# A change to a kernel

A Trainium2 kernel in Tile. Each change is traced through the code before it is run; then its result is given, and at the end why.

## The inputs

From the reference program:

~~~python
D_MODEL = 1024
BATCH = 1
SEQ = 1024
DEPTH = 1
N_MIXERS = 4
QBLOCK = 128
NORM_EPS = 1e-6
NEG_BIG = -1e30
F32 = jnp.float32
DA_HEADS = 8
DA_HEAD_DIM = 64
DA_IN_WIDTH = 3 * DA_HEADS * 2 * DA_HEAD_DIM
NSA_HEADS = 16
NSA_KV_GROUPS = 2
NSA_HEAD_DIM = 64
NSA_QBLOCK = 64
CMP_BLOCK = 32
CMP_STRIDE = 16
CMP_HIDDEN = 256
SEL_BLOCK = 64
N_SELECT = 8
WINDOW = 512
NSA_IN_WIDTH = NSA_HEADS * NSA_HEAD_DIM + 6 * NSA_KV_GROUPS * NSA_HEAD_DIM + 3 * NSA_HEADS
GDN_HEADS = 8
GDN_HEAD_DIM = 128
GDN_CHUNK = 64
GDN_IN_WIDTH = 4 * GDN_HEADS * GDN_HEAD_DIM + 2 * GDN_HEADS
CONV_WIDTH = 4
LRU_WIDTH = D_MODEL
LRU_BLOCKS = 4
LRU_C = 8.0
N_GROUPS = 4
EXPERTS_PER_GROUP = 4
N_EXPERTS = N_GROUPS * EXPERTS_PER_GROUP
TOP_K_IN_GROUP = 2
D_EXPERT = 512
kernel_name = 'hybrid_interleaved_diffattn_nsa_gdn_rglru_hmoe'
~~~

The reference program's inputs, by name, type and shape:

~~~text
x: float32 [1, 1024, 1024]
norm_mix: float32 [1, 1024]
norm_ffn: float32 [1, 1024]
da_w_in: float32 [1, 1024, 3072]
da_q_norm: float32 [1, 64]
da_k_norm: float32 [1, 64]
da_lambda_q1: float32 [1, 64]
da_lambda_k1: float32 [1, 64]
da_lambda_q2: float32 [1, 64]
da_lambda_k2: float32 [1, 64]
da_subln: float32 [1, 128]
da_w_out: float32 [1, 1024, 1024]
nsa_w_in: float32 [0, 1024, 1840]
nsa_q_norm: float32 [0, 64]
nsa_k_norm: float32 [0, 3, 64]
nsa_cmp_pos: float32 [0, 2, 32, 64]
nsa_cmp_w1: float32 [0, 2, 2048, 256]
nsa_cmp_w2: float32 [0, 2, 256, 64]
nsa_w_out: float32 [0, 1024, 1024]
gdn_w_in: float32 [0, 1024, 4112]
gdn_conv_w: float32 [0, 4, 3072]
gdn_a_log: float32 [0, 8]
gdn_dt_bias: float32 [0, 8]
gdn_out_norm: float32 [0, 128]
gdn_w_out: float32 [0, 1024, 1024]
lru_w_in: float32 [0, 1024, 2048]
lru_conv_w: float32 [0, 4, 1024]
lru_conv_b: float32 [0, 1024]
lru_w_a: float32 [0, 4, 256, 256]
lru_b_a: float32 [0, 1024]
lru_w_x: float32 [0, 4, 256, 256]
lru_b_x: float32 [0, 1024]
lru_lambda: float32 [0, 1024]
lru_w_out: float32 [0, 1024, 1024]
moe_w_group: float32 [1, 1024, 4]
moe_b_group: float32 [1, 4]
moe_w_router: float32 [1, 1024, 16]
moe_b_router: float32 [1, 16]
moe_w_gate: float32 [1, 16, 1024, 512]
moe_w_up: float32 [1, 16, 1024, 512]
moe_w_down: float32 [1, 16, 512, 1024]
~~~

## The kernel

This version passes the check below. Parts that the changes do not touch are left out, as marked.

~~~python
from contextlib import ExitStack
import concourse.bass as bass
import concourse.tile as tile
from concourse import mybir
from concourse._compat import with_exitstack
F32 = mybir.dt.float32
F32R = mybir.dt.float32r
BF = mybir.dt.bfloat16
I32 = mybir.dt.int32
AF = mybir.ActivationFunctionType
OP = mybir.AluOpType
AX = mybir.AxisListType
PSUM = bass.MemoryType.PSUM
DRAM = bass.MemoryType.DRAM
T = 1024
D = 1024
H = 8
NT = T // 128
NK = D // 128
LAMBDA_INIT = 0.2
EPS = 1e-6
NE = 16
FE = 512
CAP = 140
REM = CAP - 128
XW = D + NE
RSQRT_MAGIC = 0x5F3759DF
@with_exitstack
def trunk_layer_kernel(ctx, tc, a, out, dbg=None):
    nc = tc.nc
    vec, act, pool, pe, sp = nc.vector, nc.scalar, nc.gpsimd, nc.tensor, nc.sync
    ctx.enter_context(tc.manual_schedule())
    cst = ctx.enter_context(tc.tile_pool(name="cst", bufs=1))
    dram = ctx.enter_context(tc.tile_pool(name="dram", bufs=1, space=DRAM))
    def f(ap):
        return ap.bitcast(F32)
    uid = [0]
    def rsqrt(src, n, pl, tag, eng=None, bufs=2):
        eng = eng or pool
        t = pl.tile([128, 2, n], F32, name="rs_" + tag, bufs=bufs)
        y, u = t[:, 0], t[:, 1]
        eng.tensor_scalar(y.bitcast(I32), src.bitcast(I32), -0.5, float(RSQRT_MAGIC), op0=OP.mult, op1=OP.add)
        for _ in range(3):
            eng.tensor_mul(u, y, y)
            if eng is pool:
                eng.tensor_mul(u, u, src)
                eng.tensor_scalar(u, u, -0.5, 1.5, op0=OP.mult, op1=OP.add)
                eng.tensor_mul(y, y, u)
            else:
                eng.scalar_tensor_tensor(u, u, -0.5, src, op0=OP.mult, op1=OP.mult)
                eng.scalar_tensor_tensor(y, u, 1.5, y, op0=OP.add, op1=OP.mult)
        return y
    ident = cst.tile([128, 128], F32, name="ident")
    pool.memset(ident, 0.0)
    pool.affine_select(ident, ident, pattern=[[1, 128]], compare_op=OP.not_equal, fill=1.0,
                       base=0, channel_multiplier=-1)
    o_dram = dram.tile([H - 2, 128, T], F32, name="o_dram")
    xn_dram = dram.tile([T, XW], F32, name="xn_dram")
    xin = a["x"].rearrange("b (t p) d -> (b t) p d", p=128)
    w_in = a["da_w_in"].rearrange("o (c p) (s h e) -> p (o c) s h e", p=128, s=3, h=H)
    big = ctx.enter_context(tc.tile_pool(name="big", bufs=8))
    wp = ctx.enter_context(tc.tile_pool(name="wp", bufs=11))
    def big_tile(shape, dt, name):
        return big.tile(shape, dt, name=name, tag="b8")
    def w_tile(shape, dt, name):
        return wp.tile(shape, dt, name=name, tag="w")
    rt = ctx.enter_context(tc.tile_pool(name="rt", bufs=1))
    wr = rt.tile([128, NK, 20], F32, name="wr")
    b20 = rt.tile([128, 20], F32, name="b20")
    gcol = rt.tile([128, NK], F32, name="gcol")
    ramp = rt.tile([128, 4], F32, name="ramp")
    before = rt.tile([128, 128], BF, name="before")
    ones = rt.tile([128, 128], BF, name="ones")
    slot1 = rt.tile([128, CAP], BF, name="slot1")
    tokp = rt.tile([128, NT, 4], BF, name="tokp")
    dump = rt.tile([128, 2], F32, name="dump")
    rmask = rt.tile([128, 4], F32, name="rmask")
    thr = rt.tile([128, 8], F32, name="thr")
    rank1 = rt.tile([128, NT, NE], F32, name="rank1")
    cnt1 = rt.tile([128, NE], F32, name="cnt1")
    ia = rt.tile([128, NE, 4], F32, name="ia")
    ir = rt.tile([128, 4, 4], F32, name="ir")
    gidx = rt.tile([128, NE + 4], I32, name="gidx")
    sidx = rt.tile([128, NE + 4], I32, name="sidx")
    nround = rt.tile([128, 1], I32, name="nround")
    def routing_constants():
        with nc.allow_non_contiguous_dma(reason="small vectors"):
            sp.dma_start(gcol, a["norm_ffn"].rearrange("o (c p) -> p (o c)", p=128))
            sp.dma_start(wr[:, :, 0:4], a["moe_w_group"].rearrange("o (c p) g -> p (o c) g", p=128))
            sp.dma_start(wr[:, :, 4:20], a["moe_w_router"].rearrange("o (c p) g -> p (o c) g", p=128))
            for n, lo, k in (("moe_b_group", 0, 4), ("moe_b_router", 4, 16)):
                sp.dma_start(b20[:, lo:lo + k], bass.AP(tensor=a[n].tensor, offset=a[n].offset,
                                                          ap=[[0, 128], [1, k]]))
        pool.tensor_mul(wr, wr, gcol[:, :, None].to_broadcast([128, NK, 20]))
        imp = dict(allow_small_or_imprecise_dtypes=True)
        pool.iota(ramp, pattern=[[-1, 4]], base=4, channel_multiplier=0, **imp)
        pool.iota(thr, pattern=[[CAP, 8]], base=CAP, channel_multiplier=0, **imp)
        pool.iota(slot1, pattern=[[1, CAP]], base=1, channel_multiplier=0, **imp)
        pool.iota(dump[:, 0:1], pattern=[[0, 1]], base=T, channel_multiplier=1, **imp)
        pool.iota(dump[:, 1:2], pattern=[[0, 1]], base=-T, channel_multiplier=-1, **imp)
        pool.memset(ones, 1.0)
        pool.affine_select(before, ones, pattern=[[1, 128]], compare_op=OP.is_gt, fill=0.0,
                           base=0, channel_multiplier=-1)
        pool.memset(rmask, 1.0)
        pool.affine_select(rmask, rmask, pattern=[[-REM, 4]], compare_op=OP.is_ge, fill=0.0,
                           base=0, channel_multiplier=1)
        pool.affine_select(rmask, rmask, pattern=[[REM, 4]], compare_op=OP.is_ge, fill=0.0,
                           base=REM - 1, channel_multiplier=-1)
        pool.iota(tokp[:, :, 0], pattern=[[1, NT]], base=0, channel_multiplier=0, **imp)
        pool.iota(tokp[:, :, 1], pattern=[[0, NT]], base=0, channel_multiplier=1, **imp)
        pool.memset(tokp[:, :, 2:4], 1.0)
        pool.memset(cnt1, 1.0)
    order = [4 * j + b for b in range(4) for j in range(4)]
    def index_masks(t):
        pm = w_tile([128, NE * CAP], BF, "pm")
        def main(e):
            vec.tensor_scalar(pm[:, e * 128:e * 128 + 128], slot1[:, :128], rank1[:, t, e:e + 1], None,
                              op0=OP.is_equal)
        def rem():
            vec.tensor_tensor(pm[:, NE * 128:].rearrange("p (b j s) -> p b j s", b=4, j=4),
                              slot1[:, None, None, 128:].to_broadcast([128, 4, 4, REM]),
                              rank1[:, t].rearrange("p (j b) -> p b j", b=4)[:, :, :, None].to_broadcast([128, 4, 4, REM]),
                              op=OP.is_equal)
        return pm, [lambda: main(order[0]), rem] + [lambda e=e: main(e) for e in order[1:]]
    def index_add(t, pm, ps_pool, tag, first, part=None):
        ps = ps_pool.tile([128, NE + 4, 4], F32, name="ix", tag=tag, bufs=1)
        lo, hi = {None: (0, NE), 0: (0, 1), 1: (1, NE)}[part]
        for e in range(lo, hi):
            pe.matmul(ps[:, e], lhsT=pm[:, e * 128:e * 128 + 128], rhs=tokp[:, t], start=True, stop=True)
        if part != 1:
            for b in range(4):
                m = NE * 128 + b * 4 * REM
                pe.matmul(ps[:4 * REM, NE + b], lhsT=pm[:, m:m + 4 * REM], rhs=tokp[:, t], start=True, stop=True)
        if first:
            vec.tensor_copy(ia, ps[:, :NE])
            vec.tensor_copy(ir[:4 * REM], ps[:4 * REM, NE:])
        else:
            vec.tensor_add(ia[:, lo:hi], ps[:, lo:hi], ia[:, lo:hi])
            if part != 1:
                vec.tensor_add(ir[:4 * REM], ps[:4 * REM, NE:], ir[:4 * REM])
    def gather_index(lo, hi):
        src, p = (ia[:, lo:hi], 128) if hi <= NE else (ir, 4 * REM)
        u = rt.tile([128, NE], F32, name="ixu", bufs=2)[:p, :hi - lo]
        vec.scalar_tensor_tensor(u, src[:p, :, 0], 128.0, src[:p, :, 1], op0=OP.mult, op1=OP.add)
        vec.tensor_copy(gidx[:p, lo:hi], u)
    def scatter_index():
        for p, lo, n, src in ((128, 0, NE, ia), (4 * REM, NE, 4, ir)):
            u = rt.tile([128, 2, NE], F32, name="ixs", bufs=2)
            tok, d = u[:p, 0, :n], u[:p, 1, :n]
            vec.scalar_tensor_tensor(tok, src[:p, :, 0], 128.0, src[:p, :, 1], op0=OP.mult, op1=OP.add)
            vec.tensor_scalar(d, src[:p, :, 2], dump[:p, 1:2], dump[:p, 0:1], op0=OP.mult, op1=OP.add)
            vec.tensor_add(sidx[:p, lo:lo + n], tok, d)
    hT = {}
    es_ps, es_att = ExitStack(), ExitStack()
    if True:
        psS = es_ps.enter_context(tc.tile_pool(name="psS", bufs=2, space=PSUM))
        psQ = es_ps.enter_context(tc.tile_pool(name="psQ", bufs=1, space=PSUM))
        att = es_att.enter_context(tc.tile_pool(name="att", bufs=1))
        bias = att.tile([128, T], F32, name="bias")
        pool.iota(bias, pattern=[[1, T]], base=-(T - 128), channel_multiplier=-1,
                  allow_small_or_imprecise_dtypes=True)
        pool.affine_select(bias, bias, pattern=[[-1, T]], compare_op=OP.is_ge, fill=-1e30,
                           base=T - 128, channel_multiplier=1)
        W = {}
        WC = ((0, 3), (3, 6), (6, 8))
        def load_w(h):
            for j, (c0, c1) in enumerate(WC):
                if j < 2:
                    r = w_tile([128, 3, 384], F32, "wraw")
                else:
                    r = att.tile([128, 2, 384], F32, name="wraw2")
                for c in range(c0, c1):
                    sp.dma_start(r[:, c - c0].rearrange("p (s e) -> p s e", s=3), w_in[:, c, :, h, :])
                W["r", h, j] = r
        def split_w(h, c):
            j = c // 3
            if c % 3 == 0:
                W["H", h, j] = w_tile([128, 3, 384], F32R, "wH")
                W["L", h, j] = w_tile([128, 3, 384], F32R, "wL")
            wh, wl, r = W["H", h, j][:, c % 3], W["L", h, j][:, c % 3], W["r", h, j][:, c % 3]
            g = gm[:, c:c + 1]
            act.activation(wh, r, AF.Copy, scale=g)
            vec.scalar_tensor_tensor(wl, r, g, f(wh), op0=OP.mult, op1=OP.subtract)
        xt, RX = {}, {}
        def load_x(t):
            xt[t] = w_tile([128, D], F32, "xraw")
            sp.dma_start(xt[t], xin[t])
        def norm_x(tiles, eng):
            n = len(tiles)
            ss = att.tile([128, 2], F32, name="ssx", bufs=2)[:, :n]
            for i, t in enumerate(tiles):
                sq = att.tile([128, D], F32, name="sqx", tag="pdT", bufs=2)
                act.activation(sq, xt[t], AF.Square, accum_out=ss[:, i:i + 1])
            eng.tensor_scalar(ss, ss, 1.0 / D, EPS, op0=OP.mult, op1=OP.add)
            r = rsqrt(ss, n, att, f"x{n}", eng, 8)
            for i, t in enumerate(tiles):
                RX[t] = r[:, i:i + 1]
        def transpose_x(t):
            x = xt[t]
            hT[t] = big_tile([128, 2, NK, 128], F32R, "hT")
            both = []
            if t % 2 and t < 4:
                p8 = psS.tile([128, NK, 128], F32, name="tp8", tag="sc")
            for g in range(2):
                ps = p8[:, 4 * g:4 * g + 4] if t % 2 and t < 4 else psQ.tile([128, 4, 128], F32, name="tp", bufs=2)
                for k in range(4):
                    c = 4 * g + k
                    pe.transpose(ps[:, k], x[:, c * 128:(c + 1) * 128], ident)
                both.append((ps, hT[t][:, 0, 4 * g:4 * g + 4], hT[t][:, 1, 4 * g:4 * g + 4]))
            for ps, hh, hl in both:
                act.activation(hh, ps, AF.Copy)
            for ps, hh, hl in both:
                vec.tensor_sub(hl, ps, f(hh))
        gm8 = att.tile([NK, 128], F32, name="gm8")
        sp.dma_start(gm8, a["norm_mix"].rearrange("o (c p) -> (o c) p", p=128))
        gm = att.tile([128, NK], F32, name="gm")
        gq = att.tile([128, 2], F32, name="gq")
        sub08 = cst.tile([128, 1], F32, name="sub08")
        nlam = cst.tile([128, 1], F32, name="nlam")
        AH, AL, KM, VV = {}, {}, {}, {}
        QK, SS = {}, {}
        LEAD = 4
        def qkv(h, t, part):
            if part == 0:
                if h == 0 and t < LEAD and t % 2:
                    qkv.ps = psQ.tile([128, 384], F32, name="qkv", tag="po", bufs=1)
                elif (8 * h + t >= LEAD and (t - LEAD) % NT in (0, 2)):
                    qkv.ps = psS.tile([128, 384], F32, name="qkv", tag="sc")
                else:
                    qkv.ps = psQ.tile([128, 384], F32, name="qkv", tag="qkv", bufs=1)
# ... lines 231 to 235 left out
            if part == 1:
                rs = RX[t]
                if t % 2 == 0:
                    QK[h, t // 2] = att.tile([128, 2, 4, 64], F32, name="qk", bufs=2)
                    SS[h, t // 2] = att.tile([128, 2, 4], F32, name="ssq", bufs=2)
                qk = QK[h, t // 2][:, t % 2]
                act.activation(qk.rearrange("p a b -> p (a b)"), ps[:, :256], AF.Copy, scale=rs)
                v = att.tile([128, 2, 128], F32R, name="vHL", bufs=13)
                vb = att.tile([128, 128], BF, name="vb", bufs=13)
# ... lines 245 to 247 left out
                sq = att.tile([128, 4, 64], F32, name="sqk")
# ... lines 249 to 251 left out
        QN = {}
        def qk_norm(h, p):
            ss = SS.pop((h, p)).rearrange("p a b -> p (a b)")
            pool.tensor_scalar(ss, ss, 1.0 / 64, EPS, op0=OP.mult, op1=OP.add)
            rs = rsqrt(ss, 8, att, "qk").rearrange("p (a b) -> p a b", a=2)
            qk = QK.pop((h, p))
            qn = att.tile([128, 2, 4, 2, 64], F32, name="qn")
            QN[h, p] = qn
            for j in range(2):
                pool.tensor_mul(qn[:, j], qk[:, j][:, :, None, :].to_broadcast([128, 4, 2, 64]),
                                rs[:, j][:, :, None, None].to_broadcast([128, 4, 2, 64]))
        def qk_transpose(h, p):
            qn = QN.pop((h, p))
            if p == 0:
                KM[h] = att.tile([128, 2, T], F32R, name="KM")
            ahp = att.tile([128, 2, 2, 128], F32R, name="AH", bufs=2)
            alp = att.tile([128, 2, 2, 128], F32R, name="AL", bufs=2)
            both = []
            for j in range(2):
                ps = psQ.tile([128, 4, 128], F32, name="tp", bufs=2)
# ... lines 272 to 283 left out
        S, SC, PDT, OU, SM = {}, {}, {}, {}, {}
        def scores(h, t):
# ... lines 286 to 288 left out
            st = [att.tile([128, T], F32, name=f"st{c}", bufs=2 - c) for c in range(2)]
            S[h, t] = st[0]
            if h not in SM:
                SM[h] = att.tile([128, NT, 4], F32, name="sm", bufs=2)
            sm = SM[h][:, t]
            nm = att.tile([128, 2], F32, name="nm", bufs=2)
            tiles = []
            for c in range(2):
                if n == 2 or c == 0:
                    p2 = psS.tile([128, 2, 512], F32, name="sc")
# ... lines 299 to 305 left out
        def biased(h, t, c):
            st, sm, nm, tiles, n, wc, w = SC[h, t]
            sv = st[c][:, :w].rearrange("p (n w) -> p n w", n=n)
            bv = bias[:, T - w:].rearrange("p (n w) -> p n w", n=n)
            vec.tensor_tensor_reduce(sv, tiles[c][:, :n, :wc], bv, -1.0, 3e38, OP.add, OP.min, nm[:, c:c + 1])
        def expo(h, t, c):
            st, sm, nm, tiles, n, wc, w = SC[h, t]
            act.activation(st[c][:, :w], st[c][:, :w], AF.Exp, scale=-1.0, bias=nm[:, c:c + 1],
                           accum_out=sm[:, c:c + 1])
        def combine(h, t):
            st, sm, nm, tiles, n, wc, w = SC.pop((h, t))
            vec.reciprocal(sm[:, 2:3], sm[:, 1:2])
            vec.scalar_tensor_tensor(sm[:, 3:4], sm[:, 0:1], nlam, sm[:, 2:3], op0=OP.mult, op1=OP.mult)
            vec.scalar_tensor_tensor(st[0][:, :w], st[1][:, :w], sm[:, 3:4], st[0][:, :w],
                                     op0=OP.mult, op1=OP.add)
        def pd_transpose(h, t):
            st = S.pop((h, t))
            ph = att.tile([128, NT, 128], F32R, name="pdH", tag="pdT", bufs=2)
            pl = att.tile([128, NT, 128], BF, name="pdL", bufs=2)
            PDT[h, t] = ph, pl
            for g in range(0, t + 1, 4):
                n = min(4, t + 1 - g)
                ps = psQ.tile([128, 4, 128], F32, name="tp", tag="po" if t < 4 else "tp", bufs=1 if t < 4 else 2)
                for k in range(n):
                    pe.transpose(ps[:, k], st[:, (g + k) * 128:(g + k + 1) * 128], ident)
                act.activation(ph[:, g:g + n], ps[:, :n], AF.Copy)
                vec.tensor_sub(pl[:, g:g + n], ps[:, :n], f(ph[:, g:g + n]))
        def pv(h, t):
            if h not in OU:
                OU[h] = {}, att.tile([128, NT], F32, name="sso", bufs=2)
            ou, sso = OU[h]
            if t % 4 == 0:
                ou[t // 4] = att.tile([128, 4, 128], F32, name="ou", bufs=3)
            ph, pl = PDT.pop((h, t))
            ps = psQ.tile([128, 2, 128], F32, name="po", bufs=1)
# ... lines 341 to 353 left out
            sq = att.tile([128, 128], F32, name="sqo")
            act.activation(sq, o, AF.Square, accum_out=sso[:, t:t + 1])
        ON = {}
        def o_norm(h):
            ou, sso = OU[h]
            sm = SM.pop(h)
            e = att.tile([128, 2, NT], F32, name="epso")
            pool.tensor_mul(e[:, 0], sm[:, :, 0], sm[:, :, 0])
            pool.tensor_scalar(e[:, 0], e[:, 0], EPS, None, op0=OP.mult)
            pool.tensor_scalar(e[:, 1], sso, 1.0 / 128, None, op0=OP.mult)
            pool.tensor_add(e[:, 0], e[:, 0], e[:, 1])
            r = rsqrt(e[:, 0], NT, att, "o")
            for g in range(2):
                pool.tensor_mul(ou[g], ou[g], r[:, 4 * g:4 * g + 4, None].to_broadcast([128, 4, 128]))
        def o_transpose(h):
            ou, sso = OU.pop(h)
            oT = att.tile([128, T], F32, name="oT")
            for g in range(2):
                ps = psQ.tile([128, 4, 128], F32, name="tp", bufs=2)
                for k in range(4):
                    pe.transpose(ps[:, k], ou[g][:, k], ident)
                act.activation(oT[:, 512 * g:512 * g + 512], ps.rearrange("p a b -> p (a b)"), AF.Copy,
                               scale=sub08)
            ON[h] = oT
            if h < H - 2:
                sp.dma_start(o_dram[h], oT)
# ... lines 380 to 382 left out
        def load_gain():
            R["gain"] = w_tile([128, D], F32, "gffn")
            g = a["norm_ffn"]
            sp.dma_start(R["gain"], bass.AP(tensor=g.tensor, offset=g.offset, ap=[[0, 128], [1, D]]))
        def load_wout(k):
            wo["r", k] = w_tile([128, 2, 512], F32, "woraw")
            c, d = 2 * (k % 4), 512 * (k // 4)
            sp.dma_start(wo["r", k], w_out[:, c:c + 2, d:d + 512])
        def split_wout(k):
            wo[k] = big_tile([128, 2, 2, 512], F32R, "wo")
            r = wo.pop(("r", k))
            act.activation(wo[k][:, 0], r, AF.Copy)
            vec.tensor_sub(wo[k][:, 1], r, f(wo[k][:, 0]))
        def load_o(t):
            ORAW[t] = att.tile([128, H - 2, 128], F32, name="oraw")
            sp.dma_start(ORAW[t], o_view[:, :H - 2, t * 128:(t + 1) * 128])
        def load_res(t):
            xr[t] = w_tile([128, D], F32, "xres")
            sp.dma_start(xr[t], xin[t])
        def prep_o(t):
            oh = w_tile([128, H, 128], F32R, "oH")
            r = ORAW.pop(t)
            ol = w_tile([128, H, 128], F32R, "oL")
            for dst, src in ((slice(0, H - 2), r), (slice(H - 2, H - 1), ON[H - 2][:, None, t * 128:(t + 1) * 128])):
                act.activation(oh[:, dst], src, AF.Copy)
                vec.tensor_sub(ol[:, dst], src, f(oh[:, dst]))
            ot[t] = oh, ol
        def o_norm1(t):
            ou, sso = OU[H - 1]
            s0 = SM[H - 1][:, t, 0:1]
            e = att.tile([128, 2], F32, name="eps1", bufs=2)
            pool.tensor_mul(e[:, 0:1], s0, s0)
            pool.tensor_scalar(e[:, 0:1], e[:, 0:1], EPS, None, op0=OP.mult)
            pool.tensor_scalar(e[:, 1:2], sso[:, t:t + 1], 1.0 / 128, None, op0=OP.mult)
            pool.tensor_add(e[:, 0:1], e[:, 0:1], e[:, 1:2])
            r = rsqrt(e[:, 0:1], 1, att, "o1")
            o = ou[t // 4][:, t % 4]
            pool.tensor_scalar(o, o, r, None, op0=OP.mult)
        def o_transpose1(t):
            ou, sso = OU[H - 1]
            oh, ol = ot[t]
            ps = psQ.tile([128, 4, 128], F32, name="tp", bufs=2)
            pe.transpose(ps[:, 0], ou[t // 4][:, t % 4], ident)
            act.activation(oh[:, H - 1], ps[:, 0], AF.Copy, scale=sub08)
            vec.scalar_tensor_tensor(ol[:, H - 1], ps[:, 0], sub08, f(oh[:, H - 1]),
                                     op0=OP.mult, op1=OP.subtract)
        def out_proj(t, half, c0=0, c1=NK):
            if c0 == 0:
                if t < 4 or half == 0:
                    out_proj.ps = psQ.tile([128, 512], F32, name="op", tag="qkv", bufs=1)
                else:
                    out_proj.ps = psS.tile([128, 512], F32, name="op", tag="sc")
# ... lines 435 to 443 left out
        R = {}
        def square(t, half=None):
            if t not in R:
                R[t] = w_tile([128, XW], F32, "xn"), rt.tile([128, 2], F32, name="ss2", bufs=2)
            xn, ss = R[t]
            cs, k = (slice(0, D), 0) if half is None else (slice(512 * half, 512 * half + 512), half)
            junk = xn[:, cs] if half is None else R["T", t][0][:, 4:].rearrange("p a b -> p (a b)")
            act.activation(junk, xr[t][:, cs], AF.Square, accum_out=ss[:, k:k + 1])
        def residual(t):
            ot.pop(t)
            x2 = xr[t]
            sp.dma_start(out[t * 128:(t + 1) * 128], x2)
            if t == NT - 1:
                sp.dma_start(out[T:], x2)
                return
            square(t)
            xn, ss = R[t]
            pool.tensor_scalar(ss[:, 0:1], ss[:, 0:1], 1.0 / D, EPS, op0=OP.mult, op1=OP.add)
            R[t] = xn, rsqrt(ss[:, 0:1], 1, rt, "x2")
        def times_gain(t, x, q):
            pool.tensor_mul(R[t][0][:, :D].rearrange("p (c q) -> p c q", q=128)[:, :, q], x[:, :, q],
                            R["gain"].rearrange("p (q c) -> p c q", c=NK)[:, :, q])
        def route_x(t, halves=(0, 1)):
            if 0 in halves:
                if t < 5:
                    xT = att.tile([128, NK, 128], F32, name="x2T", tag="pdT", bufs=2)
                else:
                    xT = w_tile([128, NK, 128], F32, "x2T")
                R["T", t] = xT, psS.tile([128, NK, 128], F32, name="tp8", tag="sc")
            xT, ps = R["T", t]
            for k in range(4 * halves[0], 4 * halves[-1] + 4):
                pe.transpose(ps[:, k], xr[t][:, k * 128:(k + 1) * 128], ident)
            for g in halves:
                act.activation(xT[:, 4 * g:4 * g + 4], ps[:, 4 * g:4 * g + 4], AF.Copy)
        def logits(t, c0=0, c1=NK):
            if c0 == 0:
                R["l", t] = psQ.tile([128, 32], F32, name="lg", tag="tp", bufs=2)
            for c in range(c0, c1):
                pe.matmul(R["l", t][:, :20], lhsT=R["T", t][0][:, c], rhs=wr[:, c], start=(c == 0), stop=(c == NK - 1))
        fill = []
        class Interleaved:
            def __getattr__(self, name):
                def call(*args, **kw):
                    r = getattr(nc.vector, name)(*args, **kw)
                    if fill:
                        fill.pop(0)()
                    return r
                return call
        def flush():
            while fill:
                fill.pop(0)()
        def route(t):
            if t >= 0:
                logits(t)
                route_b(t)
            flush()
        iv = Interleaved()
        def first_of(eq, name):
            w = rt.tile([128, 5], F32, name=name, bufs=2)
            iv.tensor_tensor_reduce(w[:, :4], eq, ramp, 1.0, 0.0, OP.mult, OP.max, w[:, 4:5])
            iv.tensor_scalar(w[:, :4], w[:, :4], w[:, 4:5], None, op0=OP.is_equal)
            return w[:, :4]
        def route_b(t):
# ... lines 507 to 509 left out
            lg = rt.tile([128, 20], F32, name="lg", bufs=2)
# ... lines 511 to 519 left out
            s = rt.tile([128, 8], F32, name="rs", bufs=2)
            e4 = rt.tile([128, 4], F32, name="e4", bufs=2)
            eq = rt.tile([128, 4], F32, name="eq", bufs=2)
            m = rt.tile([128, 4, 4], F32, name="mx4", bufs=2)
            k = rt.tile([128, 4, 4, 4], F32, name="k16", bufs=2)
            o1, o2, l2, c = (k[:, i] for i in range(4))
            sel = rt.tile([128, 4, 4], BF, name="sel", bufs=2)
            rampb = ramp[:, None, :].to_broadcast([128, 4, 4])
            def wide(x):
                return x[:, :, None].to_broadcast([128, 4, 4])
            iv.tensor_reduce(s[:, 0:1], lg[:, :4], axis=AX.X, op=OP.max, negate=True)
            iv.tensor_reduce(m[:, 0], l16, axis=AX.X, op=OP.max)
            act.activation(e4, lg[:, :4], AF.Exp, bias=s[:, 0:1], accum_out=s[:, 1:2])
            iv.tensor_scalar(eq, lg[:, :4], s[:, 0:1], 0.0, op0=OP.add, op1=OP.is_equal)
            iv.tensor_tensor(o1, l16, wide(m[:, 0]), op=OP.is_equal)
            og = first_of(eq, "og")
            iv.tensor_mul(o1, o1, rampb)
            iv.tensor_reduce(m[:, 1], o1, axis=AX.X, op=OP.max)
            iv.tensor_tensor(o1, o1, wide(m[:, 1]), op=OP.is_equal)
            iv.scalar_tensor_tensor(l2, o1, -1e30, l16, op0=OP.mult, op1=OP.add)
            iv.tensor_reduce(m[:, 2], l2, axis=AX.X, op=OP.max)
            iv.tensor_tensor(o2, l2, wide(m[:, 2]), op=OP.is_equal)
            iv.tensor_sub(m[:, 3], m[:, 2], m[:, 0])
            iv.tensor_mul(o2, o2, rampb)
            iv.tensor_tensor_reduce(e4, og, m[:, 3], 1.0, 0.0, OP.mult, OP.add, s[:, 3:4])
            iv.tensor_reduce(m[:, 1], o2, axis=AX.X, op=OP.max)
            act.activation(s[:, 4:5], s[:, 3:4], AF.Exp)
            iv.reciprocal(s[:, 2:3], s[:, 1:2])
# ... lines 548 to 562 left out
        def route_r(t):
            sv = R.pop(t)
            ps = psQ.tile([128, 32], F32, name="rk", tag="tp", bufs=2)
            pe.matmul(ps[:, :16], lhsT=before, rhs=sv, start=True, stop=True)
            pe.matmul(ps[:, 16:], lhsT=ones, rhs=sv, start=True, stop=True)
            r = rt.tile([128, NE], F32, name="rk1", bufs=2)
            vec.tensor_add(r, ps[:, :16], cnt1)
            vec.tensor_mul(rank1[:, t], r, sv)
            vec.tensor_add(cnt1, ps[:, 16:], cnt1)
            R["pm", t], todo = index_masks(t)
            fill.extend(todo)
        def route_i(t, part=None, tag="po"):
            index_add(t, R["pm", t], psQ, tag, t == 0, part)
        def load_params():
            load_params.lqk = lqk = w_tile([128, 4, 64], F32, "lqk")
            with nc.allow_non_contiguous_dma(reason="small vectors"):
                for i, n in enumerate(("da_lambda_q1", "da_lambda_k1", "da_lambda_q2", "da_lambda_k2")):
                    sp.dma_start(lqk[:, i], bass.AP(tensor=a[n].tensor, offset=a[n].offset, ap=[[0, 128], [1, 64]]))
                for i, n in enumerate(("da_q_norm", "da_k_norm")):
                    for s in range(2):
                        sp.dma_start(gq[64 * s:64 * s + 64, i:i + 1], a[n].rearrange("o d -> d o"))
                sp.dma_start(sub08, a["da_subln"].rearrange("o d -> d o"))
        def lambda_and_gains():
            ld = att.tile([128, 2], F32, name="ld")
            lqk = load_params.lqk
            lj = w_tile([128, 64], F32, "lj")
            for i in range(2):
                vec.tensor_tensor_reduce(lj, lqk[:, 2 * i], lqk[:, 2 * i + 1], 1.0, 0.0, OP.mult, OP.add, ld[:, i:i + 1])
            act.activation(ld, ld, AF.Exp)
            vec.scalar_tensor_tensor(nlam, ld[:, 1:2], -LAMBDA_INIT, ld[:, 0:1], op0=OP.add, op1=OP.subtract)
            vec.scalar_tensor_tensor(gq[:, 0:1], gq[:, 0:1], 0.125, gq[:, 1:2], op0=OP.mult, op1=OP.mult)
            vec.tensor_scalar(sub08, sub08, 1.0 - LAMBDA_INIT, None, op0=OP.mult)
# ... lines 595 to 600 left out
        ps = psQ.tile([128, 4, 128], F32, name="tp", bufs=2)
# ... lines 602 to 607 left out
        def on(f_, g, *args):
            if 0 <= g < NT * H:
                f_(g // NT, g % NT, *args)
        def on1(f_, t, *args):
            if 0 <= t < NT:
                f_(t, *args)
        E0, LATE = NT * H - LEAD, 5
        def more_tokens(q):
            if q + 2 < NT:
                transpose_x(q + 2)
                for tiles in {0: [(2, 3)], 1: [(4, 5)], 3: [(6, 7)]}.get(q, ()):
                    norm_x(tiles, pool)
                if q + 5 < NT:
                    load_x(q + 5)
        def crossings(g, h, t):
            if g % 2 and 0 <= g + 1 < NT * H:
                qk_transpose((g + 1) // NT, (g + 1) % NT // 2)
            if t == (4 if h < H - 1 else 3) and 0 < h < H:
                o_transpose(h - 1)
        for g in range(-LEAD, E0 + LATE):
            h, t = divmod(g, NT)
            q = g + LEAD
            e = g - E0
            if t == 0 and 0 <= h < H:
                vec.tensor_scalar(bias, bias, 0.5, None, op0=OP.mult)
            on(scores, g)
            on(biased, g, 0)
            if g > 2:
                crossings(g, h, t)
            on(expo, g, 0)
            on(biased, g, 1)
            if e >= 0:
                on1(out_proj, e, 0)
            on(qkv, q, 0)
            on(pd_transpose, g - 1)
            on(expo, g, 1)
            on(combine, g)
            if 0 <= h < H - 1:
                if h == 0:
                    chunks = {0: (0, 1), 1: (2,), 2: (3, 4), 3: (5, 6, 7)}.get(t, ())
                else:
                    chunks = {0: (3,), 1: (4,), 2: (5,), 3: (6, 7)}.get(t, ())
                for c in chunks:
                    split_w(h + 1, c)
            if t >= 5 and 0 <= h < H - 2:
                split_w(h + 2, t - 5)
            if 0 < e + NT < NT:
                c = e + NT - 1
                split_wout(c)
                if c + 4 < NK:
                    load_wout(c + 4)
            if e == -1:
                prep_o(0)
            if e >= 0:
                on1(route_x, e - 1)
                on1(route_i, e - 3)
                on1(route_r, e - 2)
                on1(prep_o, e + 1)
                on1(o_transpose1, e + 1)
                on1(load_o, e + 2)
                on1(load_res, e + 1)
                on1(out_proj, e, 1)
                route(e - 1)
                on1(residual, e)
            if q == 0:
                transpose_x(1)
                norm_x([1], pool)
            if g <= 2:
                crossings(g, h, t)
            on(qkv, q, 1)
            on(pv, g - 1)
            if q == 0:
                more_tokens(q)
            if q % 2 and q < NT * H:
                qk_norm(q // NT, q % NT // 2)
            if t == (1 if h < H - 1 else 0) and 0 < h < H:
                o_norm(h - 1)
            if q > 0:
                more_tokens(q)
            if g == -LEAD:
                load_params()
            if g == -LEAD + 1:
                lambda_and_gains()
                load_w(1)
            if e == -2:
                load_o(0)
            if g == 9:
                routing_constants()
            if t == 3 and 0 <= h < H - 2:
                load_w(h + 2)
            if g == E0 - NT - 1:
                load_gain()
                for c in range(4):
                    load_wout(c)
            if e == -1:
                split_wout(NK - 1)
                o_transpose1(0)
                load_o(1)
                load_res(0)
            on1(o_norm1, g - 1 - NT * (H - 1))
        def late(e):
            out_proj(e, 0, 0, 4)
            route_x(e - 1)
            route_i(e - 3)
            route_r(e - 2)
            flush()
            if e == LATE:
                prep_o(e + 1)
                o_transpose1(e + 1)
                load_o(e + 2)
            if e + 1 < NT:
                load_res(e + 1)
            out_proj(e, 0, 4, NK)
            route(e - 1)
            out_proj(e, 1)
            residual(e)
        def last(start):
            t = NT - 1
            out_proj(t, 0, 0, 4)
            route_x(t - 1)
            route_i(t - 3)
            route_r(t - 2)
            flush()
            out_proj(t, 0, 4, NK)
            start(0)
            route(t - 1)
            start(1)
            out_proj(t, 1, 0, 4)
            route_x(t, (0,))
            square(t, 0)
            xn, ss = R[t]
            pool.tensor_scalar(ss[:, 0:1], ss[:, 0:1], 1.0 / D, EPS, op0=OP.mult, op1=OP.add)
            x2 = xr[t].rearrange("p (q c) -> p c q", c=NK)
            times_gain(t, x2, slice(0, 64))
            start(2)
            route_i(t - 2)
            out_proj(t, 1, 4, NK)
            square(t, 1)
            logits(t, 0, 4)
            route_x(t, (1,))
            logits(t, 4)
            residual(t)
            times_gain(t, x2, slice(64, 128))
            route_r(t - 1)
            iv.scalar_tensor_tensor(ss[:, 1:2], ss[:, 1:2], 1.0 / D, ss[:, 0:1], op0=OP.mult, op1=OP.add)
            R[t] = xn, rsqrt(ss[:, 1:2], 1, rt, "x2", iv)
            start(3)
            route_b(t)
            start(4)
            flush()
            route_i(t - 1)
            route_r(t)
            fill.pop(0)()
            fill.pop(0)()
            route_i(t, 0)
            gather_index(0, 1)
            gather_index(NE, NE + 4)
            start(5)
            flush()
            route_i(t, 1, "qkv")
            gather_index(1, NE)
            scatter_index()
            es_ps.close()
        late(LATE)
        prep_o(LATE + 2)
        o_transpose1(LATE + 2)
        es_att.close()
    wg = a["moe_w_gate"].rearrange("o e (p c) f -> p (o e) c f", p=128)
    wu = a["moe_w_up"].rearrange("o e (p c) f -> p (o e) c f", p=128)
    wd = a["moe_w_down"].rearrange("o e (c p) d -> p (o e) c d", p=128)
    def moe_round(index):
        with ExitStack() as es:
            mo = es.enter_context(tc.tile_pool(name="mo", bufs=1))
            tiles = [(0, 0), (0, 1)]
            for n in range(NE - 1):
                tiles += [(n, 2), (n, 3), (n + 1, 0), (n + 1, 1), (n, 4), (n, 5)]
            tiles[-2:-2] = [(NE - 1, 2), (NE - 1, 3)]
            tiles += [(NE - 1, 4), (NE - 1, 5)]
            LA, NR = 4, 5
            raw, WH, WL, X, Y, HX, XR, YR = {}, {}, {}, {}, {}, {}, {}, {}
            def load(g):
                if g >= len(tiles):
                    return
                n, k = tiles[g]
                e = order[n]
                r = mo.tile([128, 4, 512], F32, name="raw", bufs=5)
                raw[g] = r
                if k < 4:
                    sp.dma_start(r, (wg, wu)[k // 2][:, e, 4 * (k % 2):4 * (k % 2) + 4])
                else:
                    sp.dma_start(r, wd[:, e, :, 512 * (k - 4):512 * (k - 4) + 512])
            def split_h(g):
                if g < len(tiles):
                    WH[g] = big_tile([128, 4, 512], F32R, "mH")
                    act.activation(WH[g], raw[g], AF.Copy)
            def split_l(g):
                if g < len(tiles):
                    for i, eng in enumerate((pool, vec)):
                        split_half(g, i, eng)
            def split_half(g, i, eng):
                if i == 0:
                    WL[g] = mo.tile([128, 4, 512], BF, name="mL", bufs=4)
                cs = slice(2 * i, 2 * i + 2)
                eng.tensor_sub(WL[g][:, cs], raw[g][:, cs], f(WH[g])[:, cs])
            def ahead(g):
                split_h(g + LA + 1)
                split_l(g + LA)
                load(g + LA + 4)
            def gather(n):
                e = order[n]
                x = w_tile([128, XW], F32, "xg")
                pool.indirect_dma_start(out=x, out_offset=None, in_=xn_dram[:, :],
                                        in_offset=bass.IndirectOffsetOnAxis(ap=gidx[:, e:e + 1], axis=0))
                X["g", n] = x
            def gather_rem(b):
                x = w_tile([128, XW], F32, "xgr")
                pool.indirect_dma_start(out=x[:4 * REM], out_offset=None, in_=xn_dram[:, :],
                                        in_offset=bass.IndirectOffsetOnAxis(ap=gidx[:4 * REM, NE + b:NE + b + 1], axis=0))
                X["gr", b] = x
            def xpose_rem(b):
                x = X["gr", b]
                p = ps.tile([128, NK, 4 * REM], F32, name="tp", bufs=2)
                for c in range(NK):
                    pe.transpose(p[:, c], x[:4 * REM, c * 128:(c + 1) * 128], ident[:4 * REM, :4 * REM])
                xr = mo.tile([128, NK, 4 * REM], F32, name="xr")
                act.activation(xr, p, AF.Copy)
                cr = mo.tile([128, 5], F32, name="cr", bufs=2)
                vec.tensor_tensor_reduce(cr[:4 * REM, :4], x[:4 * REM, D + b::4], rmask[:4 * REM], 1.0, 0.0,
                                         OP.mult, OP.add, cr[:4 * REM, 4:5])
                XR[b] = xr, cr
            def xpose(n):
                x = X["g", n]
                xT = mo.tile([128, NK, 2, CAP], F32R, name="xT", bufs=2)
                xb = mo.tile([128, NK, CAP], BF, name="xb", bufs=2)
                tp = []
                for g in range(2):
                    tp.append(ps.tile([128, 4, 128], F32, name="tp", bufs=2))
                    for k in range(4):
                        c = 4 * g + k
                        pe.transpose(tp[g][:, k], x[:, c * 128:(c + 1) * 128], ident)
                def rest():
                    for g in range(2):
                        gs = slice(4 * g, 4 * g + 4)
                        act.activation(xT[:, gs, 0, :128], tp[g], AF.Copy)
                        vec.tensor_sub(xT[:, gs, 1, :128], tp[g], f(xT[:, gs, 0, :128]))
                    b, j = divmod(n, 4)
                    r = XR[b][0][:, :, REM * j:REM * j + REM]
                    act.activation(xT[:, :, 0, 128:], r, AF.Copy)
                    vec.tensor_sub(xT[:, :, 1, 128:], r, f(xT[:, :, 0, 128:]))
                    vec.tensor_copy(xb, f(xT[:, :, 0]))
                    X["T", n] = xT, xb
                return rest
            def products(g, res, rhs, rb, c0, nc_):
                wh, wl = WH.pop(g), WL.pop(g)
                def high(i, c):
                    pe.matmul(res[i // 2][:, i % 2, :2 * CAP], lhsT=wh[:, c - c0, 128 * i:128 * i + 128],
                              rhs=rhs[:, c].rearrange("p a b -> p (a b)"),
                              start=(c == 0), stop=(c == nc_ - 1), skip_group_check=True)
                def low(i, c):
                    pe.matmul(res[i // 2][:, i % 2, :CAP], lhsT=wl[:, c - c0, 128 * i:128 * i + 128], rhs=rb[:, c],
                              start=False, stop=False, skip_group_check=True)
                for j in range(0, 4, 2):
                    for i in range(j, j + 2):
                        for c in range(c0, c0 + 3):
                            high(i, c)
                    for i in range(j, j + 2):
                        for c in range(c0, c0 + 4):
                            low(i, c)
                    for i in range(j, j + 2):
                        high(i, c0 + 3)
            def results():
                return [ps.tile([128, 2, 512], F32, name="gu", bufs=3) for _ in range(2)]
            def sums(res):
                return [p[:, :, :2 * CAP].rearrange("p i (h n) -> p i n h", h=2) for p in res]
            pos, ready = [0], [LA]
            def prepare(g):
                while ready[0] <= g + max(2, int(4.9 - 0.02 * g)):
                    split_l(ready[0])
                    split_h(ready[0] + 1)
                    load(ready[0] + NR)
                    ready[0] += 1
            def half(res, rhs, rb, c0, nc_, behind=None):
                g = pos[0]
                pos[0] += 1
                products(g, res, rhs, rb, c0, nc_)
                if behind:
                    behind()
                prepare(g)
            GT = {}
            def gate(n):
                def silu():
                    GT[n] = []
                    for p in sums(res):
                        gt = mo.tile([128, 2, CAP], F32, name="gt", bufs=2)
                        vec.tensor_reduce(gt, p, axis=AX.X, op=OP.add)
                        act.activation(gt, gt, AF.Silu)
                        GT[n].append(gt)
                xT, xb = X["T", n]
                res = results()
                half(res, xT, xb, 0, NK)
                half(res, xT, xb, 4, NK, silu)
            def up(n, first, second):
                def hidden():
                    if b:
                        b()
                    HX[n] = hx, hb = w_tile([128, 4, 2, CAP], F32R, "hx"), mo.tile([128, 4, CAP], BF, name="hb", bufs=2)
                    for i, p in enumerate(sums(res)):
                        ut = mo.tile([128, 2, CAP], F32, name="ut", bufs=2)
                        qs = slice(2 * i, 2 * i + 2)
                        vec.tensor_reduce(ut, p, axis=AX.X, op=OP.add)
                        vec.tensor_mul(ut, GT[n][i], ut)
                        act.activation(hx[:, qs, 0], ut, AF.Copy)
                        vec.tensor_sub(hx[:, qs, 1], ut, f(hx[:, qs, 0]))
                        vec.tensor_copy(hb[:, qs], f(hx[:, qs, 0]))
                xT, xb = X["T", n]
                res = results()
                a_ = first() if first else None
                half(res, xT, xb, 0, NK, a_)
                b = second() if second else None
                half(res, xT, xb, 4, NK, hidden)
            def down(n, q, first=None):
                def out_():
                    if a_:
                        a_()
                    for i, p in enumerate(sums(res)):
                        vec.tensor_reduce(Y[n][:, 4 * q + 2 * i:4 * q + 2 * i + 2], p, axis=AX.X, op=OP.add)
                if q == 0:
                    Y[n] = w_tile([128, NK, CAP], F32, "yT")
                res = results()
                a_ = first() if first else None
                half(res, *HX[n], 0, 4, out_)
            def finish(n):
                b, j = divmod(n, 4)
                y = Y.pop(n)
                if j == 0:
                    YR[b] = mo.tile([128, NK, 4, REM], F32, name="yr", bufs=2)
                pool.tensor_copy(YR[b][:, :, j], y[:, :, 128:])
                return add(lambda c: y[:, c, :128], 128, order[n], X["g", n][:, D + order[n]:D + order[n] + 1])
            def finish_rem(b):
                yr = YR.pop(b)
                return add(lambda c: yr[:, c].rearrange("p a b -> p (a b)"), 4 * REM, NE + b, XR[b][1][:4 * REM, 4:5])
            def add(part, m, col, cw):
                tp = []
                for g in range(2):
                    tp.append(ps.tile([128, 4, 128], F32, name="tp", bufs=2))
                    for k in range(4):
                        pe.transpose(tp[g][:m, k], part(4 * g + k), ident)
                def rest():
                    yo = w_tile([128, D], F32, "yo")
                    for g in range(2):
                        act.activation(yo[:m, 512 * g:512 * g + 512], tp[g][:m].rearrange("p a b -> p (a b)"), AF.Copy,
                                       scale=cw)
                    pool.indirect_dma_start(out=out[:, :], out_offset=bass.IndirectOffsetOnAxis(ap=sidx[:m, col:col + 1], axis=0),
                                            in_=yo[:m], in_offset=None, compute_op=OP.add)
                return rest
            def start(part):
                if part == 0:
                    split_h(0)
                elif part == 1:
                    split_half(0, 0, pool)
                    split_half(0, 1, pool)
                    load(0 + NR)
                    split_h(1)
                elif part == 2:
                    split_h(2)
                elif part == 3:
                    split_half(1, 0, pool)
                    split_half(1, 1, pool)
                    load(1 + NR)
                    split_h(3)
                    split_h(4)
                    split_half(2, 0, pool)
                elif part == 4:
                    split_half(2, 1, pool)
                    load(2 + NR)
                else:
                    gather(0)
                    gather_rem(0)
            for g in range(NR):
                load(g)
            index(start)
            split_l(3)
            load(3 + NR)
            gather(1)
            ps = es.enter_context(tc.tile_pool(name="psm", bufs=1, space=PSUM))
            xpose_rem(0)
            xpose(0)()
            for g in range(4, LA):
                split_l(g)
                load(g + NR)
                split_h(g + 1)
            def after(n):
                if n % 4 == 1 and n > 1:
                    finish_rem(n // 4 - 1)()
                if n % 4 == 2 and n + 2 < NE:
                    xpose_rem(n // 4 + 1)
            gate(0)
            for n in range(NE - 1):
                up(n, lambda: xpose(n + 1), (lambda: finish(n - 1)) if n else None)
                if n + 2 < NE:
                    gather(n + 2)
                    if n % 4 == 1 and n + 3 < NE:
                        gather_rem((n + 3) // 4)
                gate(n + 1)
                if n == NE - 2:
                    up(NE - 1, None, None)
                down(n, 0)
                after(n)
                down(n, 1)
            n = NE - 1
            down(n, 0, lambda: finish(n - 1))
            down(n, 1)
            finish(n)()
            finish_rem(n // 4)()
    def general_rounds():
        mx = rt.tile([128, 10], F32, name="mx")
        vec.tensor_reduce(mx[:, 0:1], cnt1, axis=AX.X, op=OP.max)
        vec.tensor_scalar(mx[:, 1:9], thr, 1.0, mx[:, 0:1], op0=OP.add, op1=OP.is_lt)
        vec.tensor_reduce(mx[:, 9:10], mx[:, 1:9], axis=AX.X, op=OP.add)
        vec.tensor_copy(nround, mx[:, 9:10])
        n = nc.values_load(nround[0:1, 0:1], min_val=0, max_val=8)
        with tc.For_i(0, n):
            vec.tensor_scalar(rank1, rank1, -float(CAP), None, op0=OP.add)
            moe_round(next_index)
    def next_index(start):
        with tc.tile_pool(name="psi", bufs=1, space=PSUM) as psi:
            for t in range(NT):
                pm, todo = index_masks(t)
                for do in todo:
                    do()
                index_add(t, pm, psi, "ix", t == 0)
        gather_index(0, NE)
        gather_index(NE, NE + 4)
        scatter_index()
        for part in range(6):
            start(part)
    def first_index(start):
        for e in range(LATE + 1, NT - 1):
            late(e)
        last(start)
    moe_round(first_index)
    general_rounds()
_INS = ["x", "norm_mix", "norm_ffn", "da_w_in", "da_q_norm", "da_k_norm", "da_lambda_q1", "da_lambda_k1",
        "da_lambda_q2", "da_lambda_k2", "da_subln", "da_w_out", "moe_w_group", "moe_b_group", "moe_w_router",
        "moe_b_router", "moe_w_gate", "moe_w_up", "moe_w_down"]
def kernel(**inputs):
# ... lines 1054 to 1058 left out
    for name in _INS:
        v = _np.ascontiguousarray(inputs[name])
        arrays[f"in_{name}_dram"] = v
        aps[name] = nc.dram_tensor(f"in_{name}_dram", v.shape, mybir.dt.from_np(v.dtype), kind="ExternalInput").ap()
    out = nc.dram_tensor("out_0_dram", (T + 128, D), F32, kind="ExternalOutput").ap()
# ... lines 1064 to 1068 left out
~~~

## The check

Each version is built for the chip and then run in the instruction-level simulator with its race detector on. The run must end, and the outputs must be finite and agree with the reference within bounds. A version can fail by a data race, a semaphore race, a deadlock, NaN or inf, wrong values, a read of memory that it has not written, or a refusal by the build. The simulator fills memory that was never written with NaN and refuses most reads of bytes that still belong to an earlier tile. Tile gives a tile its slot at its first write; tiles of one tag take their slots in the order in which the code first writes them, while other ready work may be reordered; a deadlock over slots is found when the kernel is built.

## Change 1, to the kernel above

~~~diff
--- before.py
+++ after.py
@@ -59,7 +59,7 @@
     xin = a["x"].rearrange("b (t p) d -> (b t) p d", p=128)
     w_in = a["da_w_in"].rearrange("o (c p) (s h e) -> p (o c) s h e", p=128, s=3, h=H)
     big = ctx.enter_context(tc.tile_pool(name="big", bufs=8))
-    wp = ctx.enter_context(tc.tile_pool(name="wp", bufs=11))
+    wp = ctx.enter_context(tc.tile_pool(name="wp", bufs=10))
     def big_tile(shape, dt, name):
         return big.tile(shape, dt, name=name, tag="b8")
     def w_tile(shape, dt, name):
@@ -783,7 +783,7 @@
                 tiles += [(n, 2), (n, 3), (n + 1, 0), (n + 1, 1), (n, 4), (n, 5)]
             tiles[-2:-2] = [(NE - 1, 2), (NE - 1, 3)]
             tiles += [(NE - 1, 4), (NE - 1, 5)]
-            LA, NR = 4, 5
+            LA, NR = 5, 5
             raw, WH, WL, X, Y, HX, XR, YR = {}, {}, {}, {}, {}, {}, {}, {}
             def load(g):
                 if g >= len(tiles):
@@ -806,7 +806,7 @@
                         split_half(g, i, eng)
             def split_half(g, i, eng):
                 if i == 0:
-                    WL[g] = mo.tile([128, 4, 512], BF, name="mL", bufs=4)
+                    WL[g] = mo.tile([128, 4, 512], BF, name="mL", bufs=5)
                 cs = slice(2 * i, 2 * i + 2)
                 eng.tensor_sub(WL[g][:, cs], raw[g][:, cs], f(WH[g])[:, cs])
             def ahead(g):
@@ -881,7 +881,7 @@
                 return [p[:, :, :2 * CAP].rearrange("p i (h n) -> p i n h", h=2) for p in res]
             pos, ready = [0], [LA]
             def prepare(g):
-                while ready[0] <= g + max(2, int(4.9 - 0.02 * g)):
+                while ready[0] <= g + max(2, int(5.9 - 0.03 * g)):
                     split_l(ready[0])
                     split_h(ready[0] + 1)
                     load(ready[0] + NR)
~~~

### Trace

1. The diff, hunk by hunk.
- Pool `wp`, tag "w": 11 slots become 10. The tag carries wraw, wH, wL, xraw, gffn, woraw, xres, oH, oL, xn, pm, xg, hx, yT and yo.
- `LA` 4 to 5: `ready` starts at 5, and the loop `for g in range(4, LA)` now has one trip.
- `mL` 4 to 5 slots, each 4·512·2 = 4096 B.
- `prepare`: the bound `int(4.9 - 0.02*g)` becomes `int(5.9 - 0.03*g)`; this touches mL, raw and mH (tag b8, 8 slots).

2. Space. The largest "w" tile is wraw or wH, 3·384·4 = 4608 B (pm, hx and yT are 4480 B, xn 4160 B). The pool shrinks by 4608 B and `mo` grows by 4096 B. The MoE phase nets −512 B and attention −4608 B. Closed.

3. MoE start. Does the longer lead still find its tiles? `start` makes mH 0..4, mL 0..2 and loads 5, 6, 7. `split_l(3)` makes mL 3, then `load(8)`. The new trip g=4 runs `split_l(4)`, `load(9)` and `split_h(5)`. raw 5 was loaded in `start(1)`, and raw 4 is released by `split_l(4)` before load 9 needs its slot. mL 0..4 fill exactly 5 slots.

4. MoE loop. At g=0 the bound is 0+5, so `ready`=5 gives `split_l(5)`, `split_h(6)`, `load(10)`. `products(0)` precedes it, so mL 0's matmul readers are queued and its slot goes to mL 5. mH 0..6 make 7 of 8. At g=30 the bound is g+int(5.0)=35, or int(4.99..) if rounding falls low; either keeps at most five mL tiles. At g=95 int(3.05)=3, and tiles past 96 are skipped by `if g < len(tiles)` and the load guard. No new operand kind appears: mL stays BF, written by pool or vec. Closed.

5. Tag "w" in attention. Does a 10-slot pool hold what is live? For one head, `split_w` allocates wH and wL for j=0,1,2, hence 6 tiles. `load_w` takes "w" slots for j=0,1 only; j=2 is `att` wraw2. With `q = g + LEAD`, iterations t=0..3 of head h run `qkv` for tokens 4..7 of head h. Each token contracts over all 8 chunks, so all 6 tiles of head h should stay live until g=8h+7−4, that is t=3. The qkv matmul lines are left out, but W has no other consumer.

6. Middle trip, h=1, t=0 (g=8). W of head 1: 6. W of head 2, j=0: 2, allocated at h=0, t=5 by `split_w(h + 2, t - 5)`; they serve head 2 much later. wraw of head 2, j=1: loaded at h=0, t=3, last read at c=5, which `chunks = {0: (3,), 1: (4,), 2: (5,), 3: (6, 7)}` puts at t=2. That makes 9. Now `split_w(2, 3)` creates wH and wL for j=1: 10 and 11. The old count of 11 is met exactly; 10 slots leave wL without one.

7. Can another engine running ahead free a slot? At g=0 a similar overshoot exists: W[0] 6, wraw 2, xraw 6 and 7, plus wH and wL make 12 against the passing 11. That resolves because xraw 6's remaining reader is PE's `transpose_x(6)`, which does not need the blocked write. So a bare program-order count is not enough, and step 6 needs the dependency test.

8. Test for g=8. wL is written by `vec.scalar_tensor_tensor(wl, r, g, f(wh), ...)`. Possible releases: wraw j=1 needs c=3,4,5 of this very split, whose wl writes go to the missing tile. W[2] j=0 and wH j=1 are read by qkv of head 2, at g=12. W[1] needs PE to reach `qkv` q=15 at g=11. PE must first pass `scores` 9, 10 and 11, whose `sc` tiles (2 slots) are drained by vec's `biased`, behind the blocked wL write on vec. The kernel enters `tc.manual_schedule()`, and VectorE is strict FIFO by the Trainium skill's TensorE page. The cycle is: vec wL → release of W[1] → PE qkv 15 → `sc` slot → vec `biased` 9+.

9. Could the builder move the wL write later? Only if ready vector work passes it; wL is not consumed until g=12 and no other "w" first write of an unrelated kind falls at g=9 or 10, so free reordering would dissolve the cycle. The manual schedule speaks against that, though its implementation is not printed.

10. Other peak: g=51 has W[7] 6, gffn and four woraw, 11 tiles. The last woraw DMA can wait for `split_wout(0)` at g=53, which does not need it, so that one only delays.

11. Weighing. Space, mL, raw and mH close. The fault is the tenth-slot limit at g=8, repeating for later heads, where the peak of 11 tiles is fixed by the code. The forecast is a slot deadlock found at build; the residual doubt is reordering by the builder.

Verdict before the run: it deadlocks (chance of passing: 12 in 100).

### Result

The version deadlocked.

~~~text
DeadlockException: Deadlock detected!
Tile wL_609 (needed by I-611, InstTensorScalarPtr from kernel.py::183) is waiting for a slot of tag 'w' of pool 'wp' (bufs=10); all of that tag's slots are held by wH_155, wH_163, wH_171, wH_608, wL_156, wL_164, wL_172, wraw_406, wraw_410, xraw_468.
Tile tp_690 (needed by I-691, InstMatmult from kernel.py::273) is waiting for a slot of tag 'tp' (without tag= or offset=, a tile's tag is its name) of pool 'psQ' (bufs=2); all of that tag's slots are held by tp_638, tp_643.
If the tiles on a line above must be live at the same time, raise bufs= for their tag or give some of them another tag.
  line 1064, in kernel: with tile.TileContext(nc) as tc:
~~~

## Trying a fix

wL_609 is head 1's first wL, written at g=0, not at g=8 as step 8 has it. The ten holders are head 0's six wH/wL, wH_608, wraw_406 and wraw_410 from load_w(1), and xraw_468, token 7's tile. xraw 6 is already free, as step 7 says, but bufs=10 removes the slot that wL then had. Token 7 is freed by transpose_x(7) at g=1, behind qk_transpose on PE; its tp_690 likely waits for the vec subtractions of transpose_x(6), queued behind the blocked wL. The same eleven recur at g=2 (6+2+wraw+2) and at g=8. A repair can take one tile out of the tag at all three. The second raw piece is live each time; `att` can hold it in the 4608 B that `wp` gave up.

~~~diff
--- before.py
+++ after.py
@@ -166,8 +166,8 @@
         def load_w(h):
             for j, (c0, c1) in enumerate(WC):
-                if j < 2:
+                if j == 0:
                     r = w_tile([128, 3, 384], F32, "wraw")
                 else:
-                    r = att.tile([128, 2, 384], F32, name="wraw2")
+                    r = att.tile([128, c1 - c0, 384], F32, name=f"wraw{j}")
                 for c in range(c0, c1):
                     sp.dma_start(r[:, c - c0].rearrange("p (s e) -> p s e", s=3), w_in[:, c, :, h, :])
~~~

Tag w now peaks at ten at g=0 (once xraw 6 is free), g=2 and g=8. The piece wraw1 is last read at c=5, before the next load_w, so one slot serves, as for wraw2. Attention space returns to its old total; the MoE phase keeps its 512 B saving. At g=3 and g=11 ten slots suffice after qkv's part 0, likely its first chunks. At g=51 and in late(6) a load waits, without a cycle. The risk is an unseen prologue count or a later hidden cycle; passing is likely. Chance of passing: 83 in 100.

The patched version passed the check.

The pass confirms that ten slots of tag 'w' suffice once the second raw piece sits in `att`. It does not show that the failing version would also have stopped at g=2 or g=8, and the patched version was not run on a chip. The patch cures the fault and keeps every hunk; it gives up the sharing of that piece's space. The counts at g=3 and g=11 lean on left-out `qkv` lines. Line 273, where tp_690 waits, is among the left-out lines of `qk_transpose`, though the line that makes its `tp` tile is printed; that tp_638 and tp_643 belong to `transpose_x(6)` is read from program order.

## Why change 1 failed

A tile's wait for a slot can end only if some holder's last use can run without the blocked write; that follows from the message and from program order on PE and vec. Before the change the eleventh slot protected these lines: wL could take what token 6's xraw freed, since PE's `transpose_x(6)` releases it without vec draining that output.

On a chip. The build stops while the instructions are being ordered, so no program exists and nothing reaches a chip.

The trace in hindsight. The outcome was reached by a wrong instance of the right shortage. Step 8 decided it, with a cycle at g=8, while the message stops at g=0. Step 11 is false: "The fault is the tenth-slot limit at g=8"; it is met first at g=0. Step 7 had that place and its count of 12, and rightly freed xraw 6, but stopped there: 11 remain against 10, and xraw 7 waits on PE behind vec. Step 6's count of 11 at g=8 recounts correctly; whether that cycle closes was not run. Step 9's doubt about reordering is settled for g=0: the builder did not escape. Steps 5 and 8 rested partly on left-out `qkv` and `scores` lines. Step 1's list of the tiles of tag 'w' is incomplete: it leaves out lqk, lj, x2T and xgr, none of which is among the holders here. The patched version keeps the longer lead, the fifth `mL` slot and the new bound of `prepare`, and passes, which agrees with steps 3 and 4. The trace named no second fault, and none showed.

To carry over. When a shared tag loses a slot, count its live tiles wherever they may exceed the new count, the start-up trips included. After freeing what can go, ask of each remaining holder whether its last use sits behind the blocked write: by data, by the order on its engine, or through another pool's slots.
